# A change to a kernel

A Trainium2 kernel in raw Bass. Each change is traced through the code before it is run; then its result is given, and at the end why.

## The inputs

From the reference program:

~~~python
D_MODEL = 1024
BATCH = 1
SEQ = 1024
DEPTH = 1
HEAD_DIM = 64
NSA_HEADS = 8
NSA_KV_GROUPS = 2
NSA_HPG = NSA_HEADS // NSA_KV_GROUPS
NSA_WIDTH = NSA_HEADS * HEAD_DIM
CMP_BLOCK = 32
CMP_STRIDE = 16
SLC_BLOCK = 64
SLC_TOPK = 16
WIN = 512
FORCE_SCORE = 1.0e4
DIL_HEADS = 8
DIL_WIDTH = DIL_HEADS * HEAD_DIM
DIL_PATTERNS = ((128, 1), (512, 4), (2048, 16))
Q_BLOCK = 128
RMS_EPS = 1e-6
N_ALIBI_HEADS = NSA_HEADS + DIL_HEADS
C_NSA_Q = NSA_WIDTH
C_NSA_KV = 6 * NSA_KV_GROUPS * HEAD_DIM
C_NSA_GATE = 3 * NSA_HEADS
C_NSA_Z = NSA_WIDTH
C_DIL_QKV = 3 * DIL_WIDTH
C_DIL_Z = DIL_WIDTH
C_MERGE = 2 * D_MODEL
C_IN = C_NSA_Q + C_NSA_KV + C_NSA_GATE + C_NSA_Z + C_DIL_QKV + C_DIL_Z + C_MERGE
kernel_name = 'nsa_dilated_hybrid_block'
_drawn_inputs = setup_inputs
def setup_inputs(seed: int = 0) -> dict:
    key = jax.random.key(seed)
    ks = jax.random.split(key, 13)
    hd = HEAD_DIM
    def nrm(k, shape, scale):
        return jax.random.normal(k, shape, jnp.float32) * scale
    return {
        'x': nrm(ks[0], (BATCH, SEQ, D_MODEL), 1.0),
        'norm_g': 1.0 + nrm(ks[1], (DEPTH, D_MODEL), 0.05),
        'w_in': nrm(ks[2], (DEPTH, D_MODEL, C_IN), D_MODEL ** -0.5),
        'cmp_pos_k': nrm(ks[3], (DEPTH, CMP_BLOCK, hd), 0.1),
        'cmp_w1_k': nrm(ks[4], (DEPTH, CMP_BLOCK, hd, hd), (CMP_BLOCK * hd) ** -0.5),
        'cmp_w2_k': nrm(ks[5], (DEPTH, hd, hd), hd ** -0.5),
        'cmp_pos_v': nrm(ks[6], (DEPTH, CMP_BLOCK, hd), 0.1),
        'cmp_w1_v': nrm(ks[7], (DEPTH, CMP_BLOCK, hd, hd), (CMP_BLOCK * hd) ** -0.5),
        'cmp_w2_v': nrm(ks[8], (DEPTH, hd, hd), hd ** -0.5),
        'w_br_nsa': nrm(ks[9], (DEPTH, NSA_WIDTH, D_MODEL), NSA_WIDTH ** -0.5),
        'w_br_dil': nrm(ks[10], (DEPTH, DIL_WIDTH, D_MODEL), DIL_WIDTH ** -0.5),
        'w_out': nrm(ks[11], (DEPTH, D_MODEL, D_MODEL), D_MODEL ** -0.5),
        'final_g': 1.0 + nrm(ks[12], (D_MODEL,), 0.05),
    }
def setup_inputs(seed=0):
    import zlib
    import numpy as np
    out = dict(_drawn_inputs(seed))
    spreads = {}
    factors = {'norm_g': 3.587, 'cmp_pos_k': 8.0, 'cmp_w1_k': 3.6, 'cmp_w2_k': 3.553, 'cmp_pos_v': 5.347}
    for name, (base, spread) in spreads.items():
        noise = np.random.default_rng([zlib.crc32(name.encode()), seed]).standard_normal(out[name].shape)
        drawn = base * np.exp(spread * noise) if base else spread * noise
        out[name] = __import__('jax').numpy.asarray(drawn.astype(out[name].dtype))
    for name, factor in factors.items():
        out[name] = (out[name] * factor).astype(out[name].dtype)
    return out
~~~

## The kernel

This version passes the check below. Parts that the changes do not touch are left out, as marked.

~~~python
import concourse.bass as bass
from concourse import mybir
from contextlib import ExitStack
P = 128
D = 1024
T = 1024
NT = T // P
KT = D // P
DH = 64
NH = 8
NG = 2
HPG = NH // NG
CMP_BLOCK, CMP_STRIDE = 32, 16
NCMP = (T - CMP_BLOCK) // CMP_STRIDE + 1
CP = 64
WIN_TILES = 512 // P
AUG = 20
MROW = 96
KBR = 3
# ... lines 20 to 26 left out
C_GATE, C_ZN, C_DQ, C_DK, C_DV, C_ZD, C_MG = 1280, 1304, 1816, 2328, 2840, 3352, 3864
NGATE = 3 * NH
U_KSLC, U_KWIN, U_Q, U_DQ, U_DK = 0, 1, 2, 6, 10
NUNIT = 14
def program(nc, x, norm_g, w_in, pos_k, w1_k, w2_k, pos_v, w1_v, w2_v, w_br_nsa, w_br_dil, w_out, final_g,
            ident_in, masks_in, kaug_in, kaug_cmp_in, qaug_in, dil_log_in, out):
    f32, r32, b16 = mybir.dt.float32, mybir.dt.float32r, mybir.dt.bfloat16
# ... lines 34 to 41 left out
    qk_hi = nc.dram_tensor("qk_hi", (NUNIT, P, T), f32, kind="Internal").ap()
    qk_lo = nc.dram_tensor("qk_lo", (NUNIT, P, T), f32, kind="Internal").ap()
    v_dil = nc.dram_tensor("v_dil", (T, NH, 2, DH), f32, kind="Internal").ap()
    kaug = nc.dram_tensor("kaug", (2, MROW + 2 * KBR - DH, T), f32, kind="Internal").ap()
    qaug = nc.dram_tensor("qaug", (2 * NH, MROW - DH, T), f32, kind="Internal").ap()
    dil_log = nc.dram_tensor("dil_log", (2, 2, P, T), f32, kind="Internal").ap()
    top = ExitStack()
    with top:
        def sbuf(ctx, name, shape, dt=f32):
            return ctx.enter_context(nc.sbuf_tensor(name, shape, dt))
        def sem(ctx, name):
            return ctx.enter_context(nc.semaphore(name))
# ... lines 54 to 58 left out
        o_nsa = sbuf(top, "o_nsa", [P, NH // 2, T])
        xh = sbuf(top, "xh", [P, KT, T], r32)
        xl = sbuf(top, "xl", [P, KT, T], r32)
# ... lines 62 to 66 left out
        def log_parts(dve, dst, src, tmp, least, done, base):
# ... lines 68 to 73 left out
            log_step(dve, done, base + 3, nc.vector.tensor_scalar, dst, a.bitcast(bits), -127.0, LN2, ALU.add, ALU.mult)
            log_step(dve, done, base + 4, nc.vector.tensor_scalar, b, b, -1.5, None, ALU.add)
            log_step(dve, done, base + 5, nc.vector.tensor_scalar, c, b, LOG_POLY[LOG_DEGREE], None, ALU.mult)
        def log_polynomial(dve, dst, tmp, done, base):
            _, b, c = tmp
# ... lines 79 to 84 stand in the diff
        m_cmp, m_cmp_t = masks[:, 4 * P:4 * P + NT * CP], masks[0:CP, 4 * P + NT * CP:]
        v_nsa = sbuf(scope_v, "v_nsa", [P, NT, 2, NG, VS], r32)
        lgate = sbuf(scope_v, "lgate", [P, NT, KBR, NH])
        kc = sbuf(scope_v, "kc", [P, NG, 2, CP], r32)
        vc = sbuf(scope_v, "vc", [CP, NG, VS], r32)
# ... lines 90 to 97 stand in the diff
        evl = [sbuf(scope, f"evl{i}", [P, T], r32) for i in range(2)]
        src = sbuf(scope, "src", [P, 2, T])
        srcb = sbuf(scope, "srcb", [P, CMP_BLOCK, CP])
        w1bd = o_nsa[:, :, :].rearrange("p n (a e) -> p (n a) e", e=P)
        w2bd = sbuf(scope, "w2bd", [P, 2, P])
        posT = sbuf(scope, "posT", [P, 2, CMP_BLOCK])
        hid = sbuf(scope, "hid", [P, 2, CP])
        cth = sbuf(scope, "cth", [P, CP], r32)
        ctl = sbuf(scope, "ctl", [P, CP], r32)
# ... lines 107 to 112 left out
        junk = w1bd[:, 8:16, :].rearrange("p a b -> p (a b)")
        stat = sbuf(scope, "stat", [P, 4, NT])
        TU = [(C_KCMP, "src0"), (C_VCMP, "src1"), (C_KSLC, U_KSLC), (C_KWIN, U_KWIN)]
        TU += [(C_Q + P * i, U_Q + i) for i in range(4)]
        TD = [(C_DQ + P * i, U_DQ + i) for i in range(4)] + [(C_DK + P * i, U_DK + i) for i in range(4)]
# ... lines 118 to 124 stand in the diff
        for step in PLAN:
            piece0.append(a)
            use0.append(b)
            tun.append(c)
            spill.append(d)
# ... lines 130 to 135 left out
        s_const = sem(scope, "s_const")
        s_copy = sem(scope, "s_copy")
        s_aug = sem(scope, "s_aug")
        s_x = [sem(scope, f"s_x{i}") for i in range(2)]
        s_raw = [sem(scope, f"s_raw{i}") for i in range(NRAW)]
        s_w1 = sem(scope, "s_w1")
        s_cst = sem(scope, "s_cst")
        s_sq, s_ms, s_rt, s_ri, s_xs, s_xn = (sem(scope, n) for n in ("s_sq", "s_ms", "s_rt", "s_ri", "s_xs", "s_xn"))
        s_zero = sem(scope, "s_zero")
        s_blk = sem(scope, "s_blk")
        s_whi, s_wlo = sem(scope, "s_whi"), sem(scope, "s_wlo")
        s_mm = sem(scope, "s_mm")
        s_hi, s_lo = sem(scope, "s_hi"), sem(scope, "s_lo")
        s_sp = [sem(scope, f"s_sp{i}") for i in range(2)]
        s_kc = sem(scope, "s_kc")
        s_gel, s_tanh, s_hid = sem(scope, "s_gel"), sem(scope, "s_tanh"), sem(scope, "s_hid")
        s_pos = sem(scope, "s_pos")
        s_gate, s_log = sem(scope, "s_gate"), sem(scope, "s_log")
        block = nc.Block()
        with block:
# ... lines 156 to 165 left out
            def _(sp):
# ... lines 167 to 177 left out
                for i, step in enumerate(PLAN):
                    for view, q in pieces(i):
                        if p >= NRAW:
                            sp.wait_ge(s_wlo, p - NRAW + 1)
                        if step[0] == "t":
                            sp.dma_start(raw[p % NRAW][:, :].rearrange("p (k c) -> p k c", k=KT), view).then_inc(s_raw[p % NRAW], 16)
                        elif step[1] == 1:
                            sp.dma_start(raw[p % NRAW][:, :].rearrange("p (k c) -> p k c", k=2),
                                         w_in_v[:, 2 * q:2 * q + 2, C_DV:C_DV + 512]).then_inc(s_raw[p % NRAW], 16)
                        else:
                            dst = raw[p % NRAW][:, 0:2 * nwidth(0)].rearrange("p (k c) -> p k c", k=2)
# ... lines 189 to 194 stand in the diff
                    for q in range(NPIECE[step[0]]):
                        if (piece0[i] + q) % NRAW == p % NRAW:
                            count += 32 if step == ("n", 0) else 16
                        if piece0[i] + q == p:
                            return count
            def halves(i, buf_t, buf_n, q):
                step = PLAN[i]
# ... lines 202 to 207 left out
            def _(pool):
                pool.dma_start(masks[:, :], masks_in).then_inc(s_aug, 16)
                pool.dma_start(identr[:, :], ident_in).then_inc(s_aug, 16)
                for g in range(NG):
                    pool.dma_start(kc[DH:MROW + 2 * KBR, g, 1, :], kaug_cmp_in).then_inc(s_aug, 16)
# ... lines 213 to 223 left out
                for copy, given in ((kaug, kaug_in), (qaug, qaug_in), (dil_log, dil_log_in)):
                    pool.dma_start(copy, given).then_inc(s_copy, 16)
                ns = 0
                for i, step in enumerate(PLAN):
                    if step[0] == "t" and not isinstance(step[2], str):
                        pool.wait_ge(s_lo, use0[i] + 1)
                        pool.dma_start(qk_hi[step[2]], words(evh[ns % 2][:, :])).then_inc(s_sp[ns % 2], 16)
                        pool.dma_start(qk_lo[step[2]], words(evl[ns % 2][:, :])).then_inc(s_sp[ns % 2], 16)
                        ns += 1
                    if step == ("n", 1):
                        for n in range(NT):
                            pool.wait_ge(s_lo, use0[i] + n + 1)
                            pool.dma_start(v_dil[n * P:(n + 1) * P, :, 0, :],
                                           words(evh[ns % 2][:, 0:512]).rearrange("p (h d) -> p h d", d=DH)).then_inc(s_sp[ns % 2], 16)
                            pool.dma_start(v_dil[n * P:(n + 1) * P, :, 1, :],
                                           words(evl[ns % 2][:, 0:512]).rearrange("p (h d) -> p h d", d=DH)).then_inc(s_sp[ns % 2], 16)
                            ns += 1
                    if step == ("c", 0):
                        pool.wait_ge(s_mm, use0[i] + 1)
# ... lines 243 to 245 left out
                    if step == ("c", 1):
                        pool.wait_ge(s_lo, use0[i] + 1)
# ... lines 248 to 251 left out
                pool.wait_ge(s_sp[0], 16 * ns)
                pool.wait_ge(s_sp[1], 16 * ns)
                pool.wait_ge(s_kc, 96)
                pool.wait_ge(s_aug, 64)
                pool.wait_ge(s_copy, 48)
            @block.scalar
            def _(act):
                act.wait_ge(s_const, 16 * 2)
                nc.scalar.activation(identb[:, :], ident[:, :], ACT.Copy).then_inc(s_cst, 1)
# ... lines 261 to 267 left out
                for n in range(NT + 1):
                    if n < NT:
                        sumsq(n)
                    if n:
                        act.wait_ge(s_mm, n)
                        nc.scalar.activation(xh[:, :, (n - 1) * P:n * P], ps[:, (n - 1) % 4, :].rearrange("p (k t) -> p k t", k=KT),
                                             ACT.Copy).then_inc(s_hi, 1)
                def split(i):
                    step = PLAN[i]
                    for q in range(NPIECE[step[0]]):
                        p = piece0[i] + q
                        act.wait_ge(s_raw[p % NRAW], raw_count(p))
                        if step[0] == "t" and tun[i] >= 2:
                            before = max(j for j in range(i) if PLAN[j][0] == "t" and tun[j] == tun[i] - 2)
                            act.wait_ge(s_mm, use0[before] + 1)
                        if step == ("n", 1):
                            act.wait_ge(s_mm, use0[PLAN.index(("n", 0))] + NT)
                        s, h = halves(i, wth, wnh, q)
                        nc.scalar.activation(h, s, ACT.Copy).then_inc(s_whi, 1)
# ... lines 287 to 332 left out
            def _(dve):
# ... lines 334 to 348 left out
                def split(i):
                    for q in range(NPIECE[PLAN[i][0]]):
                        p = piece0[i] + q
                        dve.wait_ge(s_whi, p + 1)
                        s, h = halves(i, wth, wnh, q)
                        _, l = halves(i, wtl, wnl, q)
                        nc.vector.tensor_tensor(l, s, h.bitcast(f32), ALU.subtract).then_inc(s_wlo, 1)
                def evict(i):
# ... lines 357 to 380 left out
                    else:
# ... lines 382 to 396 left out
                        elif c == 1:
                            nc.vector.tensor_tensor(ctl[:, :], ps[:, u % 4, 0:CP], cth[:, :].bitcast(f32), ALU.subtract).then_inc(s_lo, 1)
                        else:
                            nc.vector.tensor_tensor(vc[:, :, DH:VS], ps[0:DH, u % 4, 0:P].rearrange("p (g d) -> p g d", g=NG),
                                                    vc[:, :, 0:DH].bitcast(f32), ALU.subtract).then_inc(s_lo, 1)
                def blocks(c):
                    if c == 1:
                        dve.wait_ge(s_mm, use0[PLAN.index(("c", 0))] + 1)
                    if c == 0:
                        dve.wait_ge(s_pos, 64)
                        dve.wait_ge(s_hi, use0[1] + 1)
                    a = src[:, c, :].rearrange("p (n s) -> p s n", s=CMP_STRIDE)
                    for r in range(2):
                        nc.vector.tensor_tensor(srcb[:, r * CMP_STRIDE:(r + 1) * CMP_STRIDE, 0:NCMP], a[:, :, r:r + NCMP],
                                                posT[:, c, r * CMP_STRIDE:(r + 1) * CMP_STRIDE].unsqueeze(2).to_broadcast([P, CMP_STRIDE, NCMP]),
                                                ALU.add).then_inc(s_blk, 1)
# ... lines 413 to 428 left out
            def _(pe):
# ... lines 430 to 433 left out
                for n in range(NT):
# ... lines 435 to 438 left out
                    last.then_inc(s_mm, 1)
                pe.wait_ge(s_lo, NT)
                for i, step in enumerate(PLAN):
                    if step[0] == "t":
# ... lines 443 to 445 left out
                        for half in range(2):
                            cols = slice(half * 512, half * 512 + 512)
# ... lines 448 to 451 left out
                        last.then_inc(s_mm, 1)
                    elif step[0] == "n":
                        pe.wait_ge(s_wlo, piece0[i] + 4)
                        w = nwidth(step[1])
                        for n in range(NT):
                            u = use0[i] + n
                            slot_free(u)
                            rows = slice(n * P, n * P + P)
# ... lines 460 to 463 left out
                            last.then_inc(s_mm, 1)
                    else:
# ... lines 466 to 478 left out
                        last.then_inc(s_mm, 1)
        scope.close()
        def attention(kind, o_t):
            nsa = kind == "nsa"
# ... lines 483 to 486 left out
            NQB = 2
            LAG = 4
            AFTER_M = 3
            LEAD, TAIL = (3, 5) if nsa else (2, 3)
            nbr = 3 if nsa else 1
# ... lines 492 to 502 stand in the diff
            res = sbuf(scope, f"{kind}_res", [P, T])
            negm = sbuf(scope, f"{kind}_negm", [P, 2, NT, nbr])
            sums = sbuf(scope, f"{kind}_sums", [P, 2, NT, nbr])
            lsum = sbuf(scope, f"{kind}_lsum", [P, NT * nbr])
            lg_tmp = [sbuf(scope, f"{kind}_lg{i}", [P, NT * nbr]) for i in range(3)]
            negl = sbuf(scope, f"{kind}_negl", [P, NT, nbr])
            negl2 = sbuf(scope, f"{kind}_negl2", [P, NT, 2 * nbr], r32)
            if not nsa:
                vd = [sbuf(scope, f"dil_v{i}", [P, NT, VS], r32) for i in range(2)]
                dlog_h = [sbuf(scope, f"dil_logh{i}", [P, NT * P], r32) for i in range(2)]
                dlog_l = [sbuf(scope, f"dil_logl{i}", [P, NEAR * P], r32) for i in range(2)]
            s_load = [sem(scope, f"{kind}_load{i}") for i in range(NQB)]
            s_vload = [sem(scope, f"{kind}_vload{i}") for i in range(2)]
            s_k = [sem(scope, f"{kind}_k{i}") for i in range(2)]
            s_dlog = [sem(scope, f"{kind}_dlog{i}") for i in range(2)]
            s_kaug = [sem(scope, f"{kind}_kaug{i}") for i in range(2)]
            s_s, s_ra, s_hi, s_lod, s_lop, s_pv, s_max, s_log, s_spl, s_ev, s_add, s_m = (
                sem(scope, f"{kind}_{n}") for n in ("s", "ra", "hi", "lod", "lop", "pv", "max", "log", "spl", "ev", "add", "m"))
            first, second = {}, {}
# ... lines 522 to 563 left out
            at = {e: i for i, e in enumerate(items)}
# ... lines 565 to 603 left out
            def scores_at(i, rows, c0, c1):
                b, first_col = bank[i]
                return psf[rows, b * 512 + c0 - first_col:b * 512 + c1 - first_col]
# ... lines 607 to 609 left out
            with block:
                @block.sync
                def _(sp):
                    def keys(i, u, rows, done, aug):
                        sp.dma_start(ka[i][0:DH, :].bitcast(f32), qk_hi[u, rows, :]).then_inc(done, 16)
                        sp.dma_start(ka[i][DH:P, :].bitcast(f32), qk_hi[u, rows, :]).then_inc(done, 16)
                        sp.dma_start(kb[i][0:DH, :].bitcast(f32), qk_lo[u, rows, :]).then_inc(done, 16)
                        if aug is not None:
                            sp.dma_start(kb[i][DH:MROW + 2 * KBR, :].bitcast(f32), kaug[aug]).then_inc(s_kaug[i // 2 if nsa else i], 16)
                    for h in range(NH):
                        if h == 2 and not nsa:
                            sp.dma_start(raw_z[:, :].rearrange("p (k c) -> p k c", k=KT), w_in_v[:, :, C_ZN:C_ZN + P]).then_inc(s_raw_z, 16)
                        b, bq = h % 2, h % NQB
                        if h >= NQB:
# ... lines 624 to 639 stand in the diff
                                    sp.dma_start(dlog_h[i][:, :].bitcast(f32), dil_log[0, i]).then_inc(s_dlog[i], 16)
                                    sp.dma_start(dlog_l[i][:, :].bitcast(f32), dil_log[1, i, :, first_near:first_near + NEAR * P]).then_inc(s_dlog[i], 16)
                            if h >= 2:
# ... lines 643 to 648 stand in the diff
                        rows = slice(h % 2 * DH, h % 2 * DH + DH)
                        pool.wait_ge(s_ev, 4 * h + 4)
                        if h:
                            pool.wait_ge(s_add, h)
                        if lows:
                            pool.wait_ge(s_lop, lows)
                        nc.gpsimd.tensor_tensor(o_t[rows, h // 2, :], o_t[rows, h // 2, :], res[rows, :], ALU.add).then_inc(s_add, 1)
                    lows = adds = 0
                    for i, e in enumerate(items):
                        for h, when in taken_before.items():
                            if when == i:
                                add(h)
                                adds += 1
                        if e[0] == "p2" and on_pool[p2_at[e]]:
# ... lines 663 to 671 left out
                            nc.gpsimd.tensor_tensor(pl[c % NHL][0:n, lo:hi], prob[c % NPR][0:n, lo:hi],
                                                    ph[c % NHL][0:n, lo:hi].bitcast(f32), ALU.subtract).then_inc(s_lop, 1)
                    add(NH - 1)
                @block.tensor
                def _(pe):
                    def scores(i, e):
                        if frees[i]:
                            pe.wait_ge(s_ra, frees[i])
                        if e[0] == "p1":
# ... lines 681 to 694 stand in the diff
                            kk = 2 * g + br if nsa else b
                            for c0, c1 in banks(0, k1 - k0):
                                keys = slice(k0 + c0, k0 + c1)
                                nc.tensor.matmul(scores_at(i, slice(0, P), c0, c1), q[0], ka[kk][:, keys], start=True, stop=False)
                                if nsa:
                                    marks = [(n * P - k0, n * P - k0 + P, identb[:, :], m_diag)]
                                    if br and n >= WIN_TILES:
# ... lines 702 to 710 left out
                                last = nc.tensor.matmul(scores_at(i, slice(0, P), c0, c1), q[1], kb[kk][0:DH + AUG, keys], start=False, stop=not marks)
                                for y, (x0, x1, one, mk) in enumerate(marks):
                                    last = nc.tensor.matmul(scores_at(i, slice(0, P), x0, x1), one, mk, start=False, stop=y == len(marks) - 1)
                            if nsa and br:
                                dst = scores_at(i, slice(0, P), k1 - k0, k1 - k0 + CP)
# ... lines 716 to 722 left out
                        else:
                            _, h, m, br = e
                            b, bq, g = h % 2, h % NQB, h // HPG
# ... lines 726 to 753 left out
                        last.then_inc(s_s, 1)
                    def values(e):
                        _, h, m, br = e
# ... lines 757 to 780 left out
                def _(act):
                    nmax = 0
                    def take(h):
                        act.wait_ge(s_pv, p2_at[second[h][-1]] + 1)
                        if h >= 2:
                            act.wait_ge(s_add, h - 1)
                        rows = slice(h % 2 * DH, h % 2 * DH + DH)
# ... lines 788 to 790 left out
                    for i in act_order:
# ... lines 792 to 795 left out
                        if e[0] == "p1":
                            _, h, n, br = e
                            k1 = (n + 1 - (max(0, n - WIN_TILES) if br else 0)) * P
# ... lines 799 to 804 left out
                        elif e[0] == "m":
                            act.wait_ge(s_s, i + 1)
                            nc.scalar.activation(qb[e[1] % NQB][MROW:krows, :], scores_at(i, slice(0, 2 * nbr), 0, T), ACT.Copy).then_inc(s_ra, 1)
                            act.wait_ge(s_ra, reads[i])
                            act.sem_inc(s_m, 1)
                        else:
                            _, h, m, br = e
# ... lines 812 to 814 left out
                            act.wait_ge(s_s, i + 1)
# ... lines 816 to 818 left out
                            nc.scalar.activation(prob[c % NPR][0:n, lo:hi], scores_at(i, slice(0, n), lo, hi), ACT.Exp).then_inc(s_ra, 1)
                    take(NH - 1)
                @block.vector
                def _(dve):
                    def parts(c):
                        _, h, m, br = p2s[c]
                        lo, hi = span(br, m)
                        n = CP if br == 2 else P
                        dve.wait_ge(s_ra, reads[at[p2s[c]]])
# ... lines 828 to 830 left out
                        if not on_pool[c]:
                            dve.wait_ge(s_hi, c + 1)
                            nc.vector.tensor_tensor(pl[c % NHL][0:n, lo:hi], prob[c % NPR][0:n, lo:hi],
                                                    ph[c % NHL][0:n, lo:hi].bitcast(f32), ALU.subtract).then_inc(s_lod, 1)
                    def finish(h, stage, nmax):
                        base = LOG * h + nsa
                        tmp = [t[:, :] for t in lg_tmp]
                        if stage == 0:
                            dve.wait_ge(s_ra, reads[at[first[h][-1]]])
# ... lines 840 to 845 left out
                        else:
                            n2 = negl2[:, :, :].rearrange("p n (b t) -> p n b t", t=2)
                            dve.wait_ge(s_log, base + sum(LOG_STEPS))
                            nc.vector.tensor_tensor(negl[:, :, :], negm[:, h % 2, :, :], lsum[:, :].rearrange("p (n b) -> p n b", b=nbr),
                                                    ALU.subtract).then_inc(s_spl, 1)
                            dve.wait_ge(s_spl, SPL * h + 1)
                            if nsa:
                                nc.vector.tensor_tensor(negl[:, :, :], negl[:, :, :], lgate[:, :, :, h], ALU.add).then_inc(s_spl, 1)
# ... lines 854 to 858 left out
                            nc.vector.tensor_tensor(n2[:, :, :, 1], negl[:, :, :], n2[:, :, :, 0].bitcast(f32), ALU.subtract).then_inc(s_spl, 1)
                    nmax, ready, summed, finishing = 0, [], None, None
                    for e in events:
                        if e[0] == "p1":
                            _, h, n, br = e
                            i = at[e]
                            k1 = (n + 1 - (max(0, n - WIN_TILES) if br else 0)) * P
                            nm = negm[:, h % 2, n, :]
                            dve.wait_ge(s_s, i + 1)
                            if e == first[h][0] and h >= 2:
                                dve.wait_ge(s_spl, SPL * (h - 1))
                            if br and n == 0:
                                nc.vector.tensor_reduce(nm[:, 2:3], scores_at(i, slice(0, P), k1, k1 + CP), AX.X, ALU.max, negate=True).then_inc(s_log, 1)
                                dve.wait_ge(s_log, LOG * h + 1)
                                nc.vector.tensor_scalar(nm[:, 2:3], nm[:, 2:3], -FLOOR, None, ALU.min).then_inc(s_max, 1)
                            elif br:
                                nc.vector.tensor_reduce(nm[:, 2:3], scores_at(i, slice(0, P), k1, k1 + CP), AX.X, ALU.max, negate=True).then_inc(s_max, 1)
                            nc.vector.tensor_reduce(nm[:, br:br + 1], scores_at(i, slice(0, P), 0, k1), AX.X, ALU.max, negate=True).then_inc(s_max, 1)
# ... lines 877 to 886 left out
                        if e[0] == "p1" and e == first[e[1]][-1]:
                            summed, finishing = e[1], (-1 if nsa else 0)
# ... lines 889 to 891 left out
        attention("nsa", o_nsa)
        scope_v.close()
        o_d = sbuf(top, "o_d", [P, NH // 2, T])
        raw_z = sbuf(top, "raw_z", [P, KT * P])
        s_raw_z = sem(top, "s_raw_z")
        attention("dil", o_d)
        scope = ExitStack()
        gh = sbuf(scope, "gh", [P, 2 * NH // 2, T], r32)
# ... lines 900 to 922 stand in the diff
        NZ = NH
        NM = 3 * KT
        NPC = NZ + NM + KT
        z_cols = [C_ZN + P * i for i in range(4)] + [C_ZD + P * i for i in range(4)]
        br_v = [w[0].rearrange("(k p) c -> p k c", p=P) for w in (w_br_nsa, w_br_dil)]
        wo_v = w_out[0].rearrange("(k p) e -> p k e", p=P)
        def m_step(i):
            return divmod(i - NZ, 3)
        def loads(i):
            return 2 if NZ <= i < NZ + NM and m_step(i)[1] == 2 else 1
        def raw_count(i):
            return 16 * sum(loads(j) for j in range(i % 3, i + 1, 3))
        def used(i):
            if i < NZ:
                return i + 1
            m, part = m_step(i)
            return NZ + 4 * m + (1, 2, 4)[part]
        block = nc.Block()
        with block:
            @block.sync
            def _(sp):
                for i in range(1, NPC):
                    dst = raw[i % 3][:, :].rearrange("p (k c) -> p k c", k=KT)
                    if i >= 3:
                        sp.wait_ge(s_wlo, i - 2)
                    if i < NZ:
                        sp.dma_start(dst, w_in_v[:, :, z_cols[i]:z_cols[i] + P]).then_inc(s_raw[i % 3], 16)
                    elif i < NZ + NM:
                        m, part = m_step(i)
                        if part < 2:
                            col = C_MG + part * D + m * P
                            sp.dma_start(dst, w_in_v[:, :, col:col + P]).then_inc(s_raw[i % 3], 16)
                        else:
                            for b in range(2):
# ... lines 957 to 963 stand in the diff
                    if n < 3:
                        sp.wait_ge(s_wlo, i - 2)
                    else:
                        sp.wait_ge(s_h, n - 2)
# ... lines 968 to 973 left out
                for i in range(2):
                    sp.wait_ge(s_st[i], 16 * NT // 2)
            @block.gpsimd
            def _(pool):
# ... lines 978 to 984 stand in the diff
            def _(act):
                def split(i):
                    act.wait_ge(s_raw[i % 3], raw_count(i))
                    if i < NZ + NM:
                        if i >= 2:
                            act.wait_ge(s_mm, used(i - 2))
                        dst = wth[i % 2][:, :, :].rearrange("p k c -> p (k c)")
                    else:
                        if i == NZ + NM:
                            act.wait_ge(s_mm, used(NZ + NM - 2))
                        dst = woh[:, i - NZ - NM, :]
                    nc.scalar.activation(dst, raw[i % 3][:, :], ACT.Copy).then_inc(s_whi, 1)
                split(0)
                for i in range(NZ):
                    split(i + 1)
                    act.wait_ge(s_mm, i + 1)
                    if i:
                        act.wait_ge(s_gf, i)
                    nc.scalar.activation(zg[:, 0, :], ps[:, i % 4, :], ACT.Silu).then_inc(s_zs, 1)
                    act.wait_ge(s_gf, i + 1)
                    nc.scalar.activation(gh[:, i, :], zg[:, 1, :], ACT.Copy).then_inc(s_gh, 1)
                for i in range(NZ, NZ + NM):
                    m, part = m_step(i)
                    split(i + 1)
                    if part < 2:
                        act.wait_ge(s_mm, used(i))
# ... lines 1011 to 1028 stand in the diff
                    nc.scalar.activation(junk, ot[n % 2][:, :], ACT.Square, accum_out=fstat[:, 0, n:n + 1]).then_inc(s_sq, 1)
                    act.wait_ge(s_ms, n + 1)
                    nc.scalar.activation(fstat[:, 2, n:n + 1], fstat[:, 1, n:n + 1], ACT.Sqrt).then_inc(s_rt, 1)
            @block.vector
            def _(dve):
                def split(i):
                    dve.wait_ge(s_whi, i + 1)
                    if i < NZ + NM:
                        hi, lo = (w[i % 2][:, :, :].rearrange("p k c -> p (k c)") for w in (wth, wtl))
# ... lines 1038 to 1043 stand in the diff
                    dve.wait_ge(s_zs, i + 1)
                    if i:
                        dve.wait_ge(s_gl, i)
                    o = o_nsa if i < 4 else o_d
                    nc.vector.tensor_tensor(zg[:, 1, :], o[:, i % 4, :], zg[:, 0, :], ALU.mult).then_inc(s_gf, 1)
# ... lines 1049 to 1071 stand in the diff
                        dve.wait_ge(s_st[n % 2], 16 * (n // 2))
                    nc.vector.tensor_tensor(ot[n % 2][:, :], ps[:, n % 4, :], raw[(NPC + n) % 3][:, :], ALU.add).then_inc(s_h, 1)
                    dve.wait_ge(s_sq, n + 1)
                    nc.vector.tensor_scalar(fstat[:, 1, n:n + 1], fstat[:, 0, n:n + 1], 1.0 / D, EPS, ALU.mult, ALU.add).then_inc(s_ms, 1)
                    dve.wait_ge(s_rt, n + 1)
# ... lines 1077 to 1080 left out
            def _(pe):
                def product(slot, w, ks, right_h, right_l):
                    for half in range(2):
                        cols = slice(half * 512, half * 512 + 512)
                        for k in ks:
                            nc.tensor.matmul(ps[:, slot, cols], wth[w][:, k, :], right_h[:, k, cols], start=(k == ks[0]), stop=False)
                            nc.tensor.matmul(ps[:, slot, cols], wth[w][:, k, :], right_l[:, k, cols], start=False, stop=False)
                            last = nc.tensor.matmul(ps[:, slot, cols], wtl[w][:, k, :], right_h[:, k, cols], start=False, stop=(k == ks[-1]))
                    last.then_inc(s_mm, 1)
# ... lines 1090 to 1094 left out
                for i in range(NZ, NZ + NM):
                    m, part = m_step(i)
                    pe.wait_ge(s_wlo, i + 1)
                    if part < 2:
                        if m:
                            pe.wait_ge(s_sg, 2 * (m - 1) + part + 1)
                        else:
                            pe.wait_ge(s_zs, NZ - 3 + part)
                        product(part, i % 2, range(KT), xh, xl)
                    else:
                        for b in range(2):
                            if m:
                                pe.wait_ge(s_y, 2 * (m - 1) + b + 1)
                            else:
                                pe.wait_ge(s_zs, NZ - 1 + b)
                                pe.wait_ge(s_gl, 4 * (b + 1))
                            product(2 + b, i % 2, range(4 * b, 4 * b + 4), gh, gl)
                for n in range(NT):
                    pe.wait_ge(s_ml, NMG * (n + 1))
                    if n < 2:
                        pe.wait_ge(s_sg, 2 * KT - 1 + n)
                    elif n < 4:
                        pe.wait_ge(s_y, 2 * KT - 3 + n)
                    else:
                        pe.wait_ge(s_h, n - 3)
                    for k in range(KT):
                        if n == 0:
                            pe.wait_ge(s_wlo, NZ + NM + k + 1)
                        for half in range(2):
                            cols = slice(half * 512, half * 512 + 512)
# ... lines 1125 to 1127 left out
                    last.then_inc(s_mm, 1)
        scope.close()
_INS = ['x', 'norm_g', 'w_in', 'cmp_pos_k', 'cmp_w1_k', 'cmp_w2_k', 'cmp_pos_v', 'cmp_w1_v', 'cmp_w2_v',
        'w_br_nsa', 'w_br_dil', 'w_out', 'final_g']
def constants():
# ... lines 1133 to 1149 left out
    def keys(at, branch):
        local, tile = at % P, at // P
        one = (tile[None, :] == np.arange(NT)[:, None]).astype(np.float32)
        ones = np.ones((2, at.size))
        rows = np.zeros((MROW + 2 * KBR - DH, at.size))
        rows[:AUG] = np.concatenate([ones, np.stack([local, local]), one, one])
        rows[MROW - DH + 2 * branch:MROW - DH + 2 * branch + 2] = 1.0
        return rows.astype(np.float32)
# ... lines 1158 to 1164 left out
    rows = []
# ... lines 1166 to 1170 left out
    return (np.eye(P, dtype=np.float32), masks, np.stack([keys(tt, 0), keys(tt, 1)]), keys(end, 2), np.stack(rows).astype(np.float32),
            np.stack(cut(dil_log)))
def kernel(**inputs):
# ... lines 1174 to 1179 left out
    given = [(name, _np.ascontiguousarray(inputs[name])) for name in _INS]
# ... lines 1181 to 1188 left out
~~~

## The check

Each version is built for the chip and then run in the instruction-level simulator with its race detector on. The run must end, and the outputs must be finite and agree with the reference within bounds. A version can fail by a data race, a semaphore race, a deadlock, NaN or inf, wrong values, a read of memory that it has not written, or a refusal by the build. The simulator fills memory that was never written with NaN and refuses most reads of bytes that still belong to an earlier tile. The race detector takes semaphore waits and drains, with what follows from them, as order. Queue order serves between TensorE's matmuls and transposes, except in the row-tile case below; on another engine it does not order a compute instruction's write after an earlier compute instruction's read, whatever the distance. It also counts as data races, when nothing orders them, two engines on one PSUM bank and 32-partition quadrant, reads included; two matmuls from different row tiles of one tiling mode into one bank and quadrant; and two Pool instructions in which different Q7 cores both read or both write the same 16 partitions, the cores being counted from each operand's start partition. A wait on an engine's compute instruction covers its earlier compute instructions. Most reads of SBUF or PSUM bytes last written under another tensor's name are refused, padding included.

## Change 1, to the kernel above

~~~diff
--- before.py
+++ after.py
@@ -79,6 +79,18 @@
             for k in range(LOG_DEGREE - 1, 0, -1):
                 log_step(dve, done, base + LOG_DEGREE - 1 - k, nc.vector.scalar_tensor_tensor, c, c, LOG_POLY[k], b, ALU.add, ALU.mult)
             log_step(dve, done, base + LOG_DEGREE - 1, nc.vector.scalar_tensor_tensor, dst, c, LOG_POLY[0], dst, ALU.add, ALU.add)
+        shared = [sbuf(top, f"shared{i}", [P, T], r32) for i in range(4)]
+        shared_w = [t[:, :].rearrange("p (k c) -> p k c", k=KT) for t in shared]
+        s_first = {kind: sem(top, f"s_first_{kind}") for kind in ("nsa", "dil")}
+        def load_first(sp, kind):
+            rows = slice(0, DH)
+            q, k = (U_Q, U_KSLC) if kind == "nsa" else (U_DQ, U_DK)
+            qa, qb, ka, kb = shared
+            for dst, given in ((qa[0:DH, :], qk_hi[q, rows, :]), (qb[0:DH, :], qk_hi[q, rows, :]), (qa[DH:P, :], qk_lo[q, rows, :]),
+                               (qb[DH:MROW, :], qaug[0 if kind == "nsa" else NH]),
+                               (ka[0:DH, :], qk_hi[k, rows, :]), (ka[DH:P, :], qk_hi[k, rows, :]), (kb[0:DH, :], qk_lo[k, rows, :]),
+                               (kb[DH:MROW + 2 * KBR, :], kaug[0])):
+                sp.dma_start(dst.bitcast(f32), given).then_inc(s_first[kind], 16)
         scope_v = ExitStack()
         masks = sbuf(scope_v, "masks", [P, 4 * P + NT * CP + T], b16)
         m_diag, m_win, m_diag_t, m_win_t = (masks[:, i * P:(i + 1) * P] for i in range(4))
@@ -90,8 +102,7 @@
         scope = ExitStack()
         NRAW = 3
         raw = [sbuf(scope, f"raw{i}", [P, KT * P]) for i in range(NRAW)]
-        wth = [sbuf(scope, f"wth{i}", [P, KT, P], r32) for i in range(2)]
-        wtl = [sbuf(scope, f"wtl{i}", [P, KT, P], r32) for i in range(2)]
+        wth, wtl = shared_w[0:2], shared_w[2:4]
         wnh = sbuf(scope, "wnh", [P, KT, 512], r32)
         wnl = sbuf(scope, "wnl", [P, KT, 512], r32)
         evh = [sbuf(scope, f"evh{i}", [P, T], r32) for i in range(2)]
@@ -118,7 +129,7 @@
         NN = (C_VSLC, 128), (C_VWIN, 128 + NGATE)
         PLAN = [("t",) + u for u in TU[0:4]] + [("c", 0)] + [("t",) + TU[4]] + [("c", 1)] + [("t",) + TU[5]]
         PLAN += [("c", 2)] + [("t",) + TU[6]] + [("c", 3)] + [("t",) + TU[7]] + [("n", 0)]
-        PLAN += [("t",) + u for u in TD[:-1]] + [("n", 1), ("t",) + TD[-1]]
+        PLAN += [("t",) + u for u in TD] + [("n", 1)]
         NPIECE = {"t": 1, "n": 4, "c": 0}
         NUSE = {"t": 1, "n": NT, "c": 1}
         piece0, use0, tun, spill, a, b, c, d = [], [], [], [], 0, NT, 0, 0
@@ -189,6 +200,12 @@
                             sp.dma_start(dst[:, :, 0:P], w_in_v[:, 2 * q:2 * q + 2, C_VSLC:C_VSLC + P]).then_inc(s_raw[p % NRAW], 16)
                             sp.dma_start(dst[:, :, P:], w_in_v[:, 2 * q:2 * q + 2, C_VWIN:C_VWIN + P + NGATE]).then_inc(s_raw[p % NRAW], 16)
                         p += 1
+                sp.wait_ge(s_mm, use0[-2] + 1)
+                sp.wait_ge(s_copy, 48)
+                for b in range(2):
+                    sp.wait_ge(s_sp[b], 16 * spill[-1])
+                load_first(sp, "nsa")
+                sp.wait_ge(s_first["nsa"], 16 * 8)
             def raw_count(p):
                 count = 0
                 for i, step in enumerate(PLAN):
@@ -492,11 +509,11 @@
             LOG = sum(LOG_STEPS) + nsa
             SPL = 3 + nsa
             krows = MROW + 2 * nbr
-            qa = [sbuf(scope, f"{kind}_qa{i}", [P, T], r32) for i in range(NQB)]
-            qb = [sbuf(scope, f"{kind}_qb{i}", [P, T], r32) for i in range(NQB)]
+            qa = [shared[0]] + [sbuf(scope, f"{kind}_qa{i}", [P, T], r32) for i in range(1, NQB)]
+            qb = [shared[1]] + [sbuf(scope, f"{kind}_qb{i}", [P, T], r32) for i in range(1, NQB)]
             nk = 4 if nsa else 2
-            ka = [sbuf(scope, f"{kind}_ka{i}", [P, T], r32) for i in range(nk)]
-            kb = [sbuf(scope, f"{kind}_kb{i}", [P, T], r32) for i in range(nk)]
+            ka = [shared[2]] + [sbuf(scope, f"{kind}_ka{i}", [P, T], r32) for i in range(1, nk)]
+            kb = [shared[3]] + [sbuf(scope, f"{kind}_kb{i}", [P, T], r32) for i in range(1, nk)]
             prob = [sbuf(scope, f"{kind}_prob{i}", [P, T]) for i in range(NPR)]
             ph = [sbuf(scope, f"{kind}_ph{i}", [P, T], r32) for i in range(NHL)]
             pl = [sbuf(scope, f"{kind}_pl{i}", [P, T], r32) for i in range(NHL)]
@@ -624,16 +641,18 @@
                             sp.wait_ge(s_s, at[second[h - NQB][-1]] + 1)
                         rows = slice(b * DH, (b + 1) * DH)
                         u = (U_Q if nsa else U_DQ) + h // 2
-                        sp.dma_start(qa[bq][0:DH, :].bitcast(f32), qk_hi[u, rows, :]).then_inc(s_load[bq], 16)
-                        sp.dma_start(qb[bq][0:DH, :].bitcast(f32), qk_hi[u, rows, :]).then_inc(s_load[bq], 16)
-                        sp.dma_start(qa[bq][DH:P, :].bitcast(f32), qk_lo[u, rows, :]).then_inc(s_load[bq], 16)
-                        sp.dma_start(qb[bq][DH:MROW, :].bitcast(f32), qaug[(0 if nsa else NH) + h]).then_inc(s_load[bq], 16)
+                        if h:
+                            sp.dma_start(qa[bq][0:DH, :].bitcast(f32), qk_hi[u, rows, :]).then_inc(s_load[bq], 16)
+                            sp.dma_start(qb[bq][0:DH, :].bitcast(f32), qk_hi[u, rows, :]).then_inc(s_load[bq], 16)
+                            sp.dma_start(qa[bq][DH:P, :].bitcast(f32), qk_lo[u, rows, :]).then_inc(s_load[bq], 16)
+                            sp.dma_start(qb[bq][DH:MROW, :].bitcast(f32), qaug[(0 if nsa else NH) + h]).then_inc(s_load[bq], 16)
                         if nsa:
                             if h < NG:
-                                for br in range(2):
+                                for br in range(0 if h else 1, 2):
                                     keys(NG * h + br, U_KSLC + br, slice(h * DH, (h + 1) * DH), s_k[h], br)
                         else:
-                            keys(b, U_DK + h // 2, rows, s_load[b], 0 if h < 2 else None)
+                            if h:
+                                keys(b, U_DK + h // 2, rows, s_load[b], 0 if h == 1 else None)
                             if h == 0:
                                 for i in range(2):
                                     first_near = (NT - NEAR) * P if i == 0 else 0
@@ -643,6 +662,10 @@
                                 sp.wait_ge(s_pv, p2_at[second[h - 2][-1]] + 1)
                             sp.dma_start(vd[b][:, :, :].bitcast(f32),
                                          v_dil[:, h, :, :].rearrange("(n p) a c -> p n (a c)", p=P)).then_inc(s_vload[b], 16)
+                    if nsa:
+                        sp.wait_ge(s_s, at[second[NH - 2][-1]] + 1)
+                        load_first(sp, "dil")
+                        sp.wait_ge(s_first["dil"], 16 * 8)
                 @block.gpsimd
                 def _(pool):
                     def add(h):
@@ -681,14 +704,20 @@
                             _, h, n, br = e
                             b, bq, g = h % 2, h % NQB, h // HPG
                             if e == first[h][0]:
-                                pe.wait_ge(s_load[bq], 16 * (4 if nsa else 7) * (h // NQB + 1))
-                                if nsa and h % HPG == 0:
+                                if h == 0:
+                                    pe.wait_ge(s_first[kind], 16 * 8)
+                                else:
+                                    pe.wait_ge(s_load[bq], 16 * (4 if nsa else 7) * (h // NQB + bq))
+                                if nsa and h == HPG:
                                     pe.wait_ge(s_k[g], 16 * 6)
                                     pe.wait_ge(s_kaug[g], 32)
-                                if not nsa and h < 2:
+                                if not nsa and h == 1:
                                     pe.wait_ge(s_kaug[h], 16)
                                 if not nsa and h == 0:
                                     pe.wait_ge(s_dlog[0], 32)
+                            if nsa and e == first[0][1]:
+                                pe.wait_ge(s_k[0], 16 * 3)
+                                pe.wait_ge(s_kaug[0], 16)
                             q = qa[bq][:, n * P:(n + 1) * P], qb[bq][0:DH + AUG, n * P:(n + 1) * P]
                             k0 = max(0, n - WIN_TILES) * P if br else 0
                             k1 = (n + 1) * P
@@ -900,23 +929,21 @@
         gl = sbuf(scope, "gl", [P, 2 * NH // 2, T], r32)
         zg = sbuf(scope, "zg", [P, 2, T])
         raw = [raw_z] + [sbuf(scope, f"c_raw{i}", [P, KT * P]) for i in range(2)]
-        wth = [sbuf(scope, f"c_wth{i}", [P, KT, P], r32) for i in range(2)]
-        wtl = [sbuf(scope, f"c_wtl{i}", [P, KT, P], r32) for i in range(2)]
+        wth, wtl = shared_w[0:2], shared_w[2:4]
         ot = [sbuf(scope, f"ot{i}", [P, D]) for i in range(2)]
         fstat = sbuf(scope, "fstat", [P, 4, NT])
         sg = [o_nsa[:, i, :] for i in range(2)]
         fgb, junk = o_nsa[:, 0, :], o_nsa[:, 1, :]
         woh, wol = xh, xl
-        mhs = [gh[:, i, :].rearrange("p (k t) -> p k t", k=KT) for i in range(2)]
-        mls = [gl[:, i, :].rearrange("p (k t) -> p k t", k=KT) for i in range(2)]
+        mhs, mls = wth, wtl
         def merged(k):
             return o_nsa[:, 2 + k, :] if k < 2 else zg[:, k - 2, :] if k < 4 else o_d[:, k - 4, :]
-        merged_groups = ((0, 2, o_nsa[:, 2:4, :]), (2, 4, zg[:, :, :]), (4, 8, o_d[:, :, :]))
+        merged_groups = ((0, 2, o_nsa[:, 2:4, :]), (2, 4, zg[:, :, :]), (4, KT - 1, o_d[:, 0:3, :]), (KT - 1, KT, o_d[:, 3:4, :]))
         NMG = len(merged_groups)
         s_raw = [s_raw_z] + [sem(scope, f"c_raw{i}") for i in range(2)]
         s_whi, s_wlo, s_mm = (sem(scope, f"c_{n}") for n in ("whi", "wlo", "mm"))
         s_zs, s_gf, s_gh, s_gl = (sem(scope, f"z_{n}") for n in ("zs", "gf", "gh", "gl"))
-        s_sg, s_y, s_mrg = (sem(scope, f"m_{n}") for n in ("sg", "y", "mrg"))
+        s_sg, s_y, s_mrg, s_mrg_last = (sem(scope, f"m_{n}") for n in ("sg", "y", "mrg", "mrg_last"))
         s_st = [sem(scope, f"f_st{i}") for i in range(2)]
         s_fg, s_mh, s_ml, s_h, s_sq, s_ms, s_rt, s_ri, s_fin = (sem(scope, f"f_{n}") for n in (
             "fg", "mh", "ml", "h", "sq", "ms", "rt", "ri", "fin"))
@@ -957,7 +984,7 @@
                                 sp.dma_start(dst[:, 4 * b:4 * b + 4, :], br_v[b][:, :, m * P:(m + 1) * P]).then_inc(s_raw[i % 3], 16)
                     else:
                         sp.dma_start(raw[i % 3][:, :], wo_v[:, i - NZ - NM, :]).then_inc(s_raw[i % 3], 16)
-                sp.wait_ge(s_mrg, KT)
+                sp.wait_ge(s_mrg_last, 1)
                 sp.dma_start(fgb, final_g.rearrange("(a d) -> a d", a=1).partition_broadcast(P)).then_inc(s_fg, 16)
                 for n in range(NT):
                     i = NPC + n
@@ -978,7 +1005,7 @@
                 for i in range(NZ):
                     pool.wait_ge(s_gh, i + 1)
                     nc.gpsimd.tensor_tensor(gl[:, i, :], zg[:, 1, :], gh[:, i, :].bitcast(f32), ALU.subtract).then_inc(s_gl, 1)
-                for m in range(KT):
+                for m in range(KT - 1):
                     pool.wait_ge(s_y, 2 * (m + 1))
                     nc.gpsimd.tensor_tensor(merged(m), sg[0], sg[1], ALU.add).then_inc(s_mrg, 1)
             @block.scalar
@@ -1011,18 +1038,20 @@
                         if m:
                             act.wait_ge(s_mrg, m)
                         nc.scalar.activation(sg[part], ps[:, part, :], ACT.Sigmoid).then_inc(s_sg, 1)
+                def msplit(n, groups):
+                    if n:
+                        act.wait_ge(s_mm, NZ + 4 * KT + n - 1)
+                    for k0, k1, cols in groups:
+                        nc.scalar.activation(mhs[n % 2][:, k0:k1, :], cols[:, :, n * P:(n + 1) * P], ACT.Copy).then_inc(s_mh, 1)
+                act.wait_ge(s_mrg, KT - 1)
+                msplit(0, merged_groups[:-1])
                 for i in range(NZ + NM + 1, NPC):
                     split(i)
-                def msplit(n):
-                    if n == 0:
-                        act.wait_ge(s_mrg, KT)
-                    act.wait_ge(s_mm, NZ + 4 * KT + max(n - 1, 0))
-                    for k0, k1, cols in merged_groups:
-                        nc.scalar.activation(mhs[n % 2][:, k0:k1, :], cols[:, :, n * P:(n + 1) * P], ACT.Copy).then_inc(s_mh, 1)
-                msplit(0)
+                act.wait_ge(s_mrg_last, 1)
+                msplit(0, merged_groups[-1:])
                 for n in range(NT):
                     if n + 1 < NT:
-                        msplit(n + 1)
+                        msplit(n + 1, merged_groups)
                     act.wait_ge(s_h, n + 1)
                     if n:
                         act.wait_ge(s_sq, n)
@@ -1038,6 +1067,11 @@
                     else:
                         hi, lo = woh[:, i - NZ - NM, :], wol[:, i - NZ - NM, :]
                     nc.vector.tensor_tensor(lo, raw[i % 3][:, :], hi.bitcast(f32), ALU.subtract).then_inc(s_wlo, 1)
+                def msplit(n, g):
+                    k0, k1, cols = merged_groups[g]
+                    dve.wait_ge(s_mh, NMG * n + g + 1)
+                    nc.vector.tensor_tensor(mls[n % 2][:, k0:k1, :], cols[:, :, n * P:(n + 1) * P], mhs[n % 2][:, k0:k1, :].bitcast(f32),
+                                            ALU.subtract).then_inc(s_ml, 1)
                 split(0)
                 for i in range(NZ):
                     split(i + 1)
@@ -1049,23 +1083,25 @@
                 for i in range(NZ, NZ + NM):
                     m, part = m_step(i)
                     split(i + 1)
+                    if i == NZ + NM - 1:
+                        for g in range(NMG - 1):
+                            msplit(0, g)
                     if part == 2:
                         for b in range(2):
+                            if m == KT - 1:
+                                for j in range(NZ + NM + 1 + 3 * b, NZ + NM + 4 + 3 * b):
+                                    split(j)
                             dve.wait_ge(s_sg, 2 * m + b + 1)
                             dve.wait_ge(s_mm, NZ + 4 * m + 3 + b)
                             nc.vector.tensor_tensor(sg[b], ps[:, 2 + b, :], sg[b], ALU.mult).then_inc(s_y, 1)
-                for i in range(NZ + NM + 1, NPC):
-                    split(i)
-                def msplit(n):
-                    dve.wait_ge(s_mh, NMG * (n + 1))
-                    for k0, k1, cols in merged_groups:
-                        nc.vector.tensor_tensor(mls[n % 2][:, k0:k1, :], cols[:, :, n * P:(n + 1) * P], mhs[n % 2][:, k0:k1, :].bitcast(f32),
-                                                ALU.subtract).then_inc(s_ml, 1)
-                msplit(0)
+                dve.wait_ge(s_y, 2 * KT)
+                nc.vector.tensor_tensor(merged(KT - 1), sg[0], sg[1], ALU.add).then_inc(s_mrg_last, 1)
+                split(NPC - 1)
+                msplit(0, NMG - 1)
                 dve.wait_ge(s_fg, 16)
                 for n in range(NT):
-                    if n + 1 < NT:
-                        msplit(n + 1)
+                    for g in range(NMG if n + 1 < NT else 0):
+                        msplit(n + 1, g)
                     dve.wait_ge(s_mm, NZ + 4 * KT + n + 1)
                     dve.wait_ge(s_raw[(NPC + n) % 3], raw_count(NPC + n))
                     if n >= 2:
~~~

### Trace

1. Inventory, in diff order.
- Top scope gains `shared0..3` (`[P, T]` r32), `shared_w`, `s_first` for two kinds, and `load_first` (8 DMAs).
- Projection phase: `wth, wtl` become views of `shared`, and `PLAN` ends with `("n", 1)`.
- Projection sync: waits on `s_mm`, `s_copy`, `s_sp`, then `load_first(sp, "nsa")`.
- Attention: index 0 of `qa`, `qb`, `ka`, `kb` is shared. The head 0 loads go, and a dil prefetch ends nsa.
- PE: the waits on `s_load`, `s_k`, `s_kaug`, `s_first` are recounted.
- Final phase: `wth`/`wtl` and `mhs`/`mls` lie on `shared`. There are four merged groups and `s_mrg_last`.
- The last merge moves from Pool to DVE, and the splits are reordered on ACT and DVE.

2. Space and views. Each shared tensor takes 1024*4 = 4 KiB per partition, 16 KiB in all. The projection gives up four 4 KiB buffers, each attention gives up `qa0`, `qb0`, `ka0`, `kb0`, and the final phase gives up four. Every phase keeps its total. The tensors enter `top` before `scope_v`, so the stack still nests. `shared_w` is `[P, 8, 128]`, the old shape.

3. Does the nsa prefetch overwrite live weights? `PLAN[-2]` is the last `TD` unit and `PLAN[-1]` is `("n", 1)`, whose weights are `wnh`/`wnl`. `sp.wait_ge(s_mm, use0[-2] + 1)` is met once that unit's matmuls finish. The Trainium skill (TensorE page) says that matmuls complete in program order, so earlier units are covered too. PE began them after the splits of ACT and DVE, so those accesses precede as well. No later "t" step writes `wth`.

4. Are the DRAM sources complete? Spilled "t" units number 2 + 4 from `TU` and 8 from `TD`, 14 in all. Taking `spill[-1]` as the count before the last step, as its use beside `piece0` indicates, the wait is 16*14 = 224. Each `s_sp[b]` receives 7 spills of 32 = 224. Could a later spill fill this count? Spill 14 reuses `evh[0]`, so its eviction must follow spill 12's completion; the eviction's own wait is in left-out lines. The final count is 22 spills, 11*32 = 352 = 16*22, agreeing with Pool's final wait. `s_copy` reaches 48, covering `kaug` and `qaug`.

5. Shapes of `load_first`. `qb[64:96]` is 32 rows, as `qaug` has 96-64. `kb[64:102]` is 38 rows, as `kaug` has 96+6-64. `qa` and `ka` get both halves. Eight DMAs give 128, the value waited for. Each kind has its own semaphore. Units and rows match head 0: `U_Q`/`U_KSLC` with `qaug[0]`, `U_DQ`/`U_DK` with `qaug[NH]`. Rows 96 up of `qb[0]` come from ACT in the "m" item before second-pass use.

6. Load counts. Nsa, 4 DMAs per head: h=1 waits 64*(0+1) = 64; h=2 waits 64*(1+0) = 64, the first load on `s_load[0]`; h=7 waits 64*(3+1) = 256, four odd heads. Dil, 7 per head: h=1 waits 112, h=6 waits 336 after heads 2, 4, 6. `s_kaug[1]` gets 16 from dil head 1. Head 2 passes `None` and keeps the augmentation rows of `kb[0]` from `load_first`.

7. Nsa keys. At h=0 only br=1 is loaded into index 1: `s_k[0]` = 48 and `s_kaug[0]` = 16. At h=1 both branches load indices 2 and 3: 96 and 32, waited for at h == 4. Could PE read `ka[1]` before the wait at `first[0][1]`? Only if `first[0][0]` has br=1. The construction of `first` is left out. An order with br=0 first, whether by n or by branch, makes the wait early enough; nothing printed shows the reverse. This remains an open dependence.

8. Does the dil prefetch overwrite live nsa operands? It waits for `s_s` past `second[6][-1]`, the last item of the last even head. Head 7 uses `qa[1]`, `qb[1]` and keys 2 and 3. Keys 0 served heads 0 to 3. The ACT write in "m" touches rows 96:102 of `qb[0]`, while the prefetch writes rows 0:96. No overlap exists, and the data were written in the projection phase. PE in dil waits on `s_first["dil"]`.

9. Final phase, `msplit(0)` on ACT. It writes `mhs[0]` = `wth[0]` with no `s_mm` wait of its own. Who reads `wth[0]` last? Product i=30; product 31 uses slot 1. ACT's earlier `split(32)` waits for `used(NZ + NM - 2)` = `used(30)`, so slot 0 is free. PE had waited for `s_wlo` 31, so DVE's read of slot 0 is over. DVE's write of `mls[0]` follows `s_mh`, hence the same wait. For n=1 ACT waits 40, the end of product 31; for n=2 it waits 41, the first output matmul. Both slots are guarded.

10. Counts with `NMG` = 4. ACT gives `s_mh` 1..3 for groups 0..2 after `s_mrg` 7, then 4 after `s_mrg_last`. DVE waits g+1, then 4. `s_ml` reaches 4 before PE's n=0. For n=7 DVE waits up to 32 and PE waits 32. Groups cover k = 0..7: 2+2+3+1.

11. Cycle check near i=31. DVE does `split(32)`, so `s_wlo` = 33 and PE can run product 31 (it waits 32). DVE then waits for `s_mh` 3. ACT needs `s_mrg` 7, which needs `s_y` 14, given at m=6. ACT then splits 33..39 while DVE takes 33..35, the b=0 product, 36..38, the b=1 product, the add, and 39. The load of piece 39 waits for `s_wlo` 37, DVE's split 36, which waits for nothing later. `s_mrg_last` needs `s_y` 16, and PE needs only `s_y` 13 and 14 for product 31. No cycle forms.

12. The moved add. DVE reads `sg[0]`, `sg[1]` after `s_y` 16, its own completed multiplies, and writes `o_d[:, 3, :]`. Its earlier read of that slice at i=7 is ordered: `s_gf` 8 to ACT, `s_gh` 8 to Pool, `s_gl` 8 to PE, `s_mm` back to DVE. Pool's reads of `sg` end at `s_mrg` 7, for which ACT waits before the sigmoid of m=7. `fgb` and `junk` overwrite `sg` only after `s_mrg_last`, which follows the add. All is SBUF and fp32, legal for DVE.

13. `woh`/`wol` overwrite `xh`/`xl` from split 32 onward, after `used(30)`, their last reader. PSUM slots 2 and 3 are reused after `s_y` 15 and 16, slots 0 and 1 after `s_sg` 15 and 16. These hold unchanged.

14. Forecast: no fault follows from the printed lines. The riskiest new access is the early write of `mhs[0]` into `wth[0]`, closed by `act.wait_ge(s_mm, used(NZ + NM - 2))` in `split(32)`. The remaining doubt is the branch of `first[0][0]` and the hidden projection loops under the new `PLAN` order. A pass is expected.

Verdict before the run: it passes the check (chance of passing: 84 in 100).

### Result

The version passed the check.

## Why change 1 passed

A near version deadlocked:

~~~text
DeadlockException: Deadlock detected!
simulate(): machine quiescent with 15 timeline(s) still parked — deadlock:
  Core 0: PE waits for SP, SP waits for PE.
  Core 0: PE is stuck at I-4346 (Matmult, kernel.py:725): nsa_load1 (Sem135) is 192 and must be >= 256. SP I-2151 (DMACopy, kernel.py:647) would add 16, but comes 8 instructions after I-2142, where SP is stuck; 3 more instructions would add to it.
  Core 0: SP is stuck at I-2142 (DMACopy, kernel.py:93): nsa_s (Sem144) is 225 and must be >= 254. PE I-4350 (Matmult, kernel.py:740) would add 1, but comes 4 instructions after I-4346, where PE is stuck; 46 more instructions would add to it.
[cut]
~~~

From that version to this one:

~~~diff
--- before.py
+++ after.py
@@ -206,4 +206,5 @@
                     sp.wait_ge(s_sp[b], 16 * spill[-1])
                 load_first(sp, "nsa")
+                sp.wait_ge(s_first["nsa"], 16 * 8)
             def raw_count(p):
                 count = 0
@@ -634,7 +635,4 @@
                             sp.dma_start(kb[i][DH:MROW + 2 * KBR, :].bitcast(f32), kaug[aug]).then_inc(s_kaug[i // 2 if nsa else i], 16)
                     for h in range(NH):
-                        if h == NH - 1 and nsa:
-                            sp.wait_ge(s_s, at[second[h - 1][-1]] + 1)
-                            load_first(sp, "dil")
                         if h == 2 and not nsa:
                             sp.dma_start(raw_z[:, :].rearrange("p (k c) -> p k c", k=KT), w_in_v[:, :, C_ZN:C_ZN + P]).then_inc(s_raw_z, 16)
@@ -665,4 +663,8 @@
                             sp.dma_start(vd[b][:, :, :].bitcast(f32),
                                          v_dil[:, h, :, :].rearrange("(n p) a c -> p n (a c)", p=P)).then_inc(s_vload[b], 16)
+                    if nsa:
+                        sp.wait_ge(s_s, at[second[NH - 2][-1]] + 1)
+                        load_first(sp, "dil")
+                        sp.wait_ge(s_first["dil"], 16 * 8)
                 @block.gpsimd
                 def _(pool):
~~~

The easiest place to break is the position of the dil prefetch in SP's nsa queue. It must wait for `s_s` to reach `at[second[NH - 2][-1]] + 1`, since head 6 is the last user of `qa[0]` and `qb[0]`. PE, however, issues head 7's first scores before head 6's second pass ends.

In the near version that wait stood at `h == NH - 1`, ahead of head 7's own loads. SP stuck with `nsa_s` at 225, needing 254. PE stuck with `nsa_load1` at 192, which is three odd heads of four 16-count DMAs. It needed 16 * 4 * (3 + 1) = 256, for its head 7 wait. The four missing DMAs, I-2151 and three more, stood behind SP's wait, and the increments SP needed stood behind PE's.

Here the `if nsa:` block follows the whole head loop. Head 7's loads wait only for `second[NH - 1 - NQB][-1]`, which is head 5. They are issued before SP waits for head 6, so `s_load[1]` reaches 256, PE goes on, and `s_s` can pass 254. The deciding rule, visible in the code and the message, is that a wait holds back everything later in that engine's program.

On a chip. No chip run of this version is shown, and a pass in the simulator leaves that open.

The trace in hindsight. The forecast was right. Steps 6 and 8 hold the needed parts: head 7 needs `s_load[1]` at 256, and the prefetch waits for the end of head 6. Step 8 tested only whether the prefetch is ordered against or disjoint from live operands, not where its wait stands in SP's queue, and step 11 traced cycles only in the final phase, so the SP and PE cycle was never tested. Steps 4 and 7 rested partly on left-out lines: the eviction's wait, the meaning of `spill[-1]`, and the branch of `first[0][0]`. The pass settles for the simulator that these, and the reordered `PLAN`, cause no failure.

To carry over. When a prefetch for the next phase is put on a load queue, check that its wait for an old reader does not stand before a load which the consuming engine, with its passes interleaved across heads, needs before it reaches that reader.
